# A change to a kernel

A Trainium2 kernel in Tile for eight cores. Each change is traced through the code before it is run; then its result is given, and at the end why.

## The inputs

From the reference program:

~~~python
D_MODEL = 2048
BATCH = 1
SEQ = 256
DEPTH = 2
DEC_BATCH = 1
DEC_SEQ = 512
PAST_LEN = 128
HEAD_DIM = 64
N_HEADS_TOTAL = D_MODEL // HEAD_DIM
H_C = N_HEADS_TOTAL // 4
H_A = (N_HEADS_TOTAL - H_C) // 2
H_B = N_HEADS_TOTAL - H_C - H_A
KV_A = H_A // 4
KV_B = H_B // 4
KV_C = H_C // 4
C_PATTERNS = ((128, 1), (512, 4), (2048, 16))
N_C_GROUPS = len(C_PATTERNS)
D_MIX = (H_A + H_B + H_C) * HEAD_DIM
BLOCK = 128
WIN_A = 128
GRID_W = 64
ROPE_THETA = 10000.0
T5_BUCKETS = 32
T5_MAX_DISTANCE = 1024
N_BIAS_HEADS = H_A + N_C_GROUPS * H_C
RMS_EPS = 1e-6
NEG_INF = -1e30
SPLIT_SIZES = (
    H_A * HEAD_DIM, KV_A * HEAD_DIM, KV_A * HEAD_DIM, H_A * HEAD_DIM,
    H_B * HEAD_DIM, KV_B * HEAD_DIM, KV_B * HEAD_DIM, H_B * HEAD_DIM,
    N_C_GROUPS * H_C * HEAD_DIM, N_C_GROUPS * KV_C * HEAD_DIM, N_C_GROUPS * KV_C * HEAD_DIM, H_C * HEAD_DIM,
)
D_IN_PROJ = sum(SPLIT_SIZES)
kernel_name = "hybrid_parallel_group_encoder"
_drawn_inputs = setup_float32
def setup_float32(seed: int = 0) -> dict:
    key = jax.random.key(0)
    ks = jax.random.split(key, 13)
    f32 = jnp.float32
    return {
        "x_prompt": jax.random.normal(ks[0], (BATCH, SEQ, D_MODEL), f32),
        "x_sample": jax.random.normal(ks[1], (DEC_BATCH, DEC_SEQ, D_MODEL), f32),
        "ln_g": 1.0 + 0.05 * jax.random.normal(ks[2], (DEPTH, D_MODEL), f32),
        "w_in": jax.random.normal(ks[3], (DEPTH, D_MODEL, D_IN_PROJ), f32) * D_MODEL ** -0.5,
        "q_norm_a": 1.0 + 0.05 * jax.random.normal(ks[4], (DEPTH, HEAD_DIM), f32),
        "k_norm_a": 1.0 + 0.05 * jax.random.normal(ks[5], (DEPTH, HEAD_DIM), f32),
        "sink_a": 0.5 * jax.random.normal(ks[6], (DEPTH, H_A), f32),
        "q_norm_b": 1.0 + 0.05 * jax.random.normal(ks[7], (DEPTH, HEAD_DIM), f32),
        "k_norm_b": 1.0 + 0.05 * jax.random.normal(ks[8], (DEPTH, HEAD_DIM), f32),
        "q_norm_c": 1.0 + 0.05 * jax.random.normal(ks[9], (DEPTH, HEAD_DIM), f32),
        "k_norm_c": 1.0 + 0.05 * jax.random.normal(ks[10], (DEPTH, HEAD_DIM), f32),
        "rel_bias": 0.1 * jax.random.normal(ks[11], (T5_BUCKETS, N_BIAS_HEADS), f32),
        "w_out": jax.random.normal(ks[12], (DEPTH, D_MIX, D_MODEL), f32) * D_MIX ** -0.5,
    }
def setup_float32(seed=0):
    import zlib
    import numpy as np
    out = dict(_drawn_inputs(seed))
    spreads = {}
    factors = {'ln_g': 6.004,
     'q_norm_a': 8.0,
     'k_norm_a': 8.0,
     'sink_a': 8.0,
     'q_norm_b': 8.0,
     'k_norm_b': 8.0,
     'q_norm_c': 8.0,
     'k_norm_c': 8.0,
     'rel_bias': 8.0}
    for name, (base, spread) in spreads.items():
        noise = np.random.default_rng([zlib.crc32(name.encode()), seed]).standard_normal(out[name].shape)
        drawn = base * np.exp(spread * noise) if base else spread * noise
        out[name] = jnp.asarray(drawn.astype(out[name].dtype))
    for name, factor in factors.items():
        out[name] = (out[name] * factor).astype(out[name].dtype)
    return out
def setup_inputs():
    return {k: jnp.asarray(v).astype(jnp.bfloat16) for k, v in setup_float32(0).items()}
~~~

## The kernel

This version passes the check below. Parts that the changes do not touch are left out, as marked.

~~~python
# ... lines 1 to 5 stand in the diff
import concourse.bass as bass
from concourse import mybir
dt = mybir.dt
ALU = mybir.AluOpType
ACTF = mybir.ActivationFunctionType
AX = mybir.AxisListType
F32, F32R, F16, BF = dt.float32, dt.float32r, dt.float16, dt.bfloat16
ALL = [list(range(8))]
EPS = 1e-6
NEG = -1e30
TOK = 768
NCH = 16
S_U2 = 1.0 / 64.0
S_MIX = 1.0 / 16.0
# ... lines 20 to 37 left out
def _consts():
    c = {}
    cols = []
    for d in range(-3, 4):
        for t in range(-WT, WT + 1):
            r = abs(4 * t + d)
            cols.append((4 * t + d, None if r <= 64 else (33 if r <= 128 else 32)))
    gc = [(4 * t, None if abs(t) <= 64 else 32) for t in range(-64, 65)]
    gc += [(4 * t, None if t % 4 == 0 else 32) for t in range(-127, 129)]
    c["oh"] = _onehot(cols, 34).astype(ml_dtypes.bfloat16)
    c["ohg"] = _onehot(gc, 34).astype(ml_dtypes.bfloat16)
# ... lines 49 to 90 left out
def kernel(tc, ins, outs):
# ... lines 92 to 98 left out
    cj = pid // 6
    half = within(pid - (pid // 2) * 2, 0, 1)
    ab_base = hi * 1920
    cst = {k: nc.inline_tensor(v, name="cst_" + k) for k, v in _consts().items()}
    cst = {k: (v.ap() if hasattr(v, "ap") and callable(v.ap) else v) for k, v in cst.items()}
    SB = tc.tile_pool(name="sb", bufs=1)
# ... lines 105 to 111 stand in the diff
        st = es_.enter_context(ST)
        nc.scalar.preload_act_table_set("natural_log_exp_and_others")
        id32 = sb.tile([128, 128], F32, name="id32", tag="id32")
        nc.sync.dma_start(out=id32[:], in_=cst["ident"][:, :])
        id16 = sb.tile([128, 128], F16, name="id16", tag="id16")
        idb = sb.tile([128, 128], BF, name="idb", tag="idb")
        nc.vector.tensor_copy(out=id16[:], in_=id32[:])
        nc.vector.tensor_copy(out=idb[:], in_=id32[:])
        xs = ins["x_prompt"].rearrange("o (i r) c -> r (o i) c", r=4), ins["x_sample"].rearrange("o (i r) c -> r (o i) c", r=4)
        XR = ins["x_prompt"].rearrange("o (i a b) c -> b (o i) a c", a=2, b=2), ins["x_sample"].rearrange("o (i r) c -> (o i) r c", r=4)
        glr = sb.tile([16, 128], BF, name="glr", tag="glr")
        nc.scalar.dma_start(out=glr[:], in_=ins["ln_g"][0].rearrange("(t p) -> t p", p=128))
        xn = []
        for c in range(2):
# ... lines 126 to 130 left out
            t = st.tile([128, 6, 1024], BF, name="xn", tag="xn", bufs=2)
# ... lines 132 to 137 left out
        nc.gpsimd.dma_start(out=flags[:], in_=cst["flags"][bass.ds(pid, 1), :, :].rearrange("o p f -> (o p) f"))
        rbs = sb.tile([34, 6], BF, name="rbs", tag="rbs")
        nc.gpsimd.dma_start(out=rbs[32:34, :], in_=cst["neg"][:, :])
        with nc.allow_non_contiguous_dma(reason="small"):
            nc.gpsimd.dma_start(out=rbs[0:32, 0:3], in_=ins["rel_bias"][:, bass.ds(rem * 3, 3)])
            for g in range(3):
                nc.gpsimd.dma_start(out=rbs[0:32, 3 + g:4 + g], in_=ins["rel_bias"][:, bass.ds(12 + 8 * g + pid, 1)])
        jf = sb.tile([128, 128], BF, name="jf", tag="jf")
        nc.sync.dma_start(out=jf[:], in_=cst["flip"][:, :])
        bo32 = wk.tile([128, 128], F32, name="bo32", tag="bo32", bufs=1)
        nc.sync.dma_start(out=bo32[:], in_=cst["bones"][:, :])
        j16 = sb.tile([128, 128], F16, name="j16", tag="j16")
        nc.gpsimd.tensor_copy(out=j16[:], in_=jf[:])
        nt = sb.tile([14, 128], BF, name="nt", tag="nt")
        for i, n in enumerate(("k_norm_a", "k_norm_b", "k_norm_c", "q_norm_a", "q_norm_b", "q_norm_c")):
            nc.gpsimd.dma_start(out=nt[2 * i:2 * i + 2, :].rearrange("l (d p) -> l d p", d=2), in_=ins[n][:, :].unsqueeze(1).to_broadcast([2, 2, 64]))
        nc.gpsimd.dma_start(out=nt[12:14, :], in_=ins["ln_g"][1][bass.ds(pid * 256, 256)].rearrange("(t p) -> t p", p=128))
        pg = px.tile([128, 16], BF, name="pg", tag="aux")
# ... lines 156 to 158 left out
        u1 = up.tile([128, NCH, TOK], F32R, name="u1", tag="u1", offset=0)
        ms4 = sb.tile([128, 6, 4], F32, name="ms4", tag="ms4")
        def xt_chunk(c):
            for k in range(4):
                kt = c * 4 + k
                if kt % 2:
                    ps = px.tile([128, TOK], BF, name="pst", tag="aux")
                else:
                    ps = pb.tile([128, TOK], BF, name="pst", tag="sc")
                for b in range(6):
                    nc.tensor.transpose(ps[:, b * 128:(b + 1) * 128], xn[c][:, b, k * 128:(k + 1) * 128], idb[:])
                if kt % 2:
                    nc.vector.tensor_scalar(out=u1[:, kt, :], in0=ps[:], scalar1=glf[:, kt:kt + 1], scalar2=None, op0=ALU.mult)
                else:
                    nc.scalar.activation(out=u1[:, kt, :], in_=ps[:], func=ACTF.Copy, scale=glf[:, kt:kt + 1])
        def xs_chunk(c):
            for b in range(6):
                if b % 3 == 1:
                    junk = st.tile([128, 512], BF, name="junkd", tag="junkd", bufs=2)
                    nc.vector.tensor_tensor_reduce(out=junk[:], in0=xn[c][:, b, :], in1=xn[c][:, b, :], scale=1.0, scalar=0.0, op0=ALU.mult, op1=ALU.add, accum_out=ms4[:, b, c:c + 1])
# ... lines 179 to 204 left out
        RT = []
        qgain, kgain = [], []
        kty = within(jj - cj, 0, 1)
        def rope_load(l):
            out = []
            for nm, N, gains in (("k", 384, kgain), ("q", TOK, qgain)):
                for cs, g in (("cos", 0), ("sin", 1)):
                    P = 64 if nm == "q" else 128
                    if l == 0:
                        t = sb.tile([128, N], F32, name=f"rt{nm}{cs}{l}", tag=f"rt{nm}{cs}")
                        b = t
                    else:
                        t = sb.tile([128, 2 * N], F16, name=f"rt{nm}{cs}{l}", tag=f"rt{nm}{cs}")
                        b = wk.tile([128, TOK], F32, name="rtb", tag="w768")
                    src = cst[cs][bass.ds(kty, 1), :, bass.ds(half * 384, 384)] if nm == "k" else cst[cs][bass.ds(hi, 1), 0:64, :]
                    nc.sync.dma_start(out=b[:P, :N], in_=src.rearrange("o p t -> (o p) t"))
                    out.append((t, b, P, N, gains, l, g))
            return out
        w_in, w_out = ins["w_in"], ins["w_out"]
        def load_w(l, hook=None):
# ... lines 225 to 242 left out
            def ld(i, eng):
                t = sb.tile([128, NCH, 128], BF, name=f"w{l}_{i}", tag="w", bufs=5)
                for d0, c0, n in pieces[i]:
                    eng.dma_start(out=t[:, :, d0:d0 + n], in_=W[:, :, bass.ds(c0, n)])
                wts[i] = t
            wo = sb.tile([128, 8, 2, 256], BF, name=f"wo{l}", tag="wo")
            ab = w_out[l][0:1536, bass.ds(pid * 256, 256)].rearrange("(r s) c -> s r c", s=192)
            cc_ = w_out[l][1536:2048, bass.ds(pid * 256, 256)].rearrange("(r s) c -> s r c", s=64)
            def ld_rest(i):
                if i < 3:
                    ld((4, 5, 7)[i], nc.sync)
                else:
                    nc.sync.dma_start(out=wo[:, :, 0, :], in_=ab[0:128])
                    nc.sync.dma_start(out=wo[0:64, :, 1, :], in_=ab[128:192])
                    nc.sync.dma_start(out=wo[64:128, :, 1, :], in_=cc_)
            for i in (0, 1, 2):
                ld(i, nc.sync)
            if hook is not None:
                RT.append(rope_load(0))
            ld(3, nc.sync)
# ... lines 263 to 271 stand in the diff
        def load_tables():
            with nc.allow_non_contiguous_dma(reason="small"):
                for l in range(2):
                    sk = sb.tile([128, 3], BF, name=f"skb{l}", tag=f"skb{l}")
                    nc.sync.dma_start(out=sk[:], in_=ins["sink_a"][l:l + 1, bass.ds(rem * 3, 3)].to_broadcast([128, 3]))
                    SKB.append(sk)
# ... lines 278 to 280 left out
            def win(o, P, D, J):
                v = LD[o:o + D * 256].rearrange("(o d j) -> o d j", o=1, j=256)[:, :, 0:J]
                a = list(list(x) for x in v.ap)
                return bass.AP(v.tensor, v.offset, [[1, P]] + a[1:])
# ... lines 285 to 294 left out
        weights = load_w(0, load_tables)
# ... lines 296 to 302 left out
        nc.vector.tensor_scalar(out=ones_s[:], in0=ones32[:], scalar1=1.0 / (16 * 2048), scalar2=None, op0=ALU.mult)
        pn = px.tile([128, 14], BF, name="pn", tag="aux")
# ... lines 305 to 307 left out
        def load_sinks():
            with nc.allow_non_contiguous_dma(reason="small"):
                for l in range(2):
                    sk = SKB[l]
                    s2 = sb.tile([128, 3], F32, name=f"sk{l}", tag=f"sk{l}")
                    nc.vector.tensor_scalar(out=s2[:], in0=sk[:], scalar1=flags[:, 0:1], scalar2=flags[:, 2:3], op0=ALU.mult, op1=ALU.add)
                    s3 = sb.tile([128, 3], F32, name=f"nsk{l}", tag=f"nsk{l}")
                    nc.vector.tensor_scalar(out=s3[:], in0=s2[:], scalar1=-1.0, scalar2=None, op0=ALU.mult)
                    sinks.append((s2, s3))
            gl2f = sb.tile([128, 2], F32, name="gl2f", tag="gl2f")
            nc.vector.tensor_scalar(out=gl2f[:], in0=nvf[:, 12:14], scalar1=S_U2, scalar2=None, op0=ALU.mult)
# ... lines 319 to 321 left out
        for l in range(2):
            nv = {n: nvf[:, 2 * i + l:2 * i + l + 1] for i, n in enumerate(("ka", "kb", "kc", "qa", "qb", "qc"))}
            ga = sb.tile([128, 2], F32, name=f"qg{l}", tag=f"qg{l}")
            t1 = wk.tile([128, 2], F32, name="t1", tag="tiny")
            nc.vector.tensor_scalar(out=t1[0:64, 0:1], in0=nv["qa"][0:64], scalar1=flags[0:64, 0:1], scalar2=-0.125, op0=ALU.mult, op1=ALU.mult)
            nc.vector.tensor_scalar(out=t1[0:64, 1:2], in0=nv["qb"][0:64], scalar1=flags[0:64, 1:2], scalar2=-0.125, op0=ALU.mult, op1=ALU.mult)
            nc.vector.tensor_tensor(out=ga[0:64, 0:1], in0=t1[0:64, 0:1], in1=t1[0:64, 1:2], op=ALU.add)
            nc.vector.tensor_scalar(out=ga[64:128, 0:1], in0=nv["qc"][64:128], scalar1=-0.125, scalar2=None, op0=ALU.mult)
            nc.vector.stream_shuffle(out=ga[:, 1:2], in_=ga[:, 0:1], mask=SWAP)
            qgain.append(ga)
            ka = sb.tile([128, 2], F32, name=f"kg{l}", tag=f"kg{l}")
            t3 = wk.tile([128, 3], F32, name="t3", tag="tiny3")
            for i, n in enumerate(("ka", "kb", "kc")):
                nc.vector.tensor_scalar(out=t3[:, i:i + 1], in0=nv[n], scalar1=flags[:, 3 + i:4 + i], scalar2=None, op0=ALU.mult)
            nc.vector.reduce_sum(out=ka[:, 0:1], in_=t3[:], axis=AX.X)
            nc.vector.stream_shuffle(out=ka[:, 1:2], in_=ka[:, 0:1], mask=SWAP)
            kgain.append(ka)
        def rope_scale(l, loaded, which):
            for t, b, P, N, gains, l_, gi in loaded[2 * which:2 * which + 2]:
                g = gains[l_][:, gi:gi + 1]
                nc.scalar.activation(out=t[:P, 0:N], in_=b[:P, :N], func=ACTF.Copy, scale=g[:P, :])
        def stats(pss, s):
# ... lines 344 to 347 left out
            for ps, a, b in pss:
                nc.vector.tensor_scalar(out=eb[:, a:b], in0=ps[0:1, :b - a], scalar1=EPS, scalar2=EPS * s * s, op0=ALU.add, op1=ALU.mult)
                nc.scalar.activation(out=rb[:, a:b], in_=ps[:, :b - a], func=ACTF.Ln, scale=s * s, bias=epb[:])
            nc.scalar.activation(out=rb[:], in_=rb[:], func=ACTF.Exp, scale=-0.5)
            return eb, rb
        def stats0():
            ms = sb.tile([128, 6], F32, name="ms", tag="ms")
            nc.vector.reduce_sum(out=ms[:], in_=ms4[:], axis=AX.X)
            dg = wk.tile([128, 6, 128], F32R, name="dg", tag="sqr")
            for b in range(6):
                nc.vector.tensor_scalar(out=dg[:, b, :], in0=id32[:], scalar1=ms[:, b:b + 1], scalar2=1.0 / 2048, op0=ALU.mult, op1=ALU.mult)
            pss = []
            for a, b in ((0, 256), (256, TOK)):
                ps = px.tile([128, 512], F32, name="msb", tag="aux")
                nc.tensor.matmul(ps[:, :b - a], onesr[:], dg[:, a // 128:b // 128, :].rearrange("p b t -> p (b t)"), start=True, stop=True)
                pss.append((ps, a, b))
# ... lines 364 to 366 left out
        late = es_.enter_context(tc.tile_pool(name="late", bufs=1, reuse_waits="tile"))
        xres = sb.tile([128, 2, TOK], F32, name="xres", tag="xres")
        def load_res():
            xo = wk.tile([128, 6, 256], BF, name="xo", tag="rr")
            cs = bass.ds(pid * 256, 256)
# ... lines 372 to 374 left out
            for t in range(2):
                ps = px.tile([128, TOK], BF, name="pst", tag="aux")
                for b in range(6):
                    nc.tensor.transpose(ps[:, b * 128:(b + 1) * 128], xo[:, b, t * 128:(t + 1) * 128], idb[:])
                nc.vector.tensor_copy(out=xres[:, t, :], in_=ps[:])
        def casts(l, wt, eng):
            if l:
                return lambda kt: wt[:, kt, :]
            wr = []
            for q in range(4):
                t = wk.tile([128, 4, 128], F32R, name="wr", tag="wr", bufs=5)
                eng.tensor_copy(out=t[:], in_=wt[:, q * 4:q * 4 + 4, :])
                wr.append(t)
# ... lines 388 to 394 stand in the diff
        def proj(l, wt, u, eng, lw=None):
# ... lines 396 to 402 stand in the diff
                        yield None
                yield (acc[:, :b - a], a, b)
        def chain(gens):
            prev = None
            for g in gens:
                for _ in range(5):
                    if prev is not None:
                        next(prev, None)
                    next(g)
                    yield
                if prev is not None:
                    drain(prev)
                prev = g
            for _ in prev:
                yield
        def drain(g):
            for _ in g:
                pass
        def rev(ap):
# ... lines 422 to 424 left out
            return bass.AP(v.tensor, v.offset + 127, a)
        def normed_g(l, pieces, ebrow, cosg, sing, dst, teng):
            N, P = TOK, 64
            RD = F32 if l == 0 else F16
            sq = wk.tile([128, TOK], F32R, name="sq", tag="sqr")
            raw = wk.tile([128, TOK], RD, name="raw", tag="w768")
            r = wk.tile([128, TOK], F32, name="r", tag="rr")
            def ssq(a, b):
                ps = px.tile([128, 512], F32, name="pss", tag="aux")
                nc.tensor.matmul(ps[:, :b - a], bones[:], sq[:, a:b], start=True, stop=False)
                nc.tensor.matmul(ps[:, :b - a], onesr[0:1, :], ebrow(a, b), start=False, stop=True)
                nc.scalar.activation(out=r[:, a:b], in_=ps[:, :b - a], func=ACTF.Ln)
            pend = None
            for piece in pieces:
# ... lines 439 to 441 left out
                if piece is not None:
                    ps, a, b = piece
                    nc.scalar.activation(out=sq[:, a:b], in_=ps, func=ACTF.Square)
                    nc.scalar.copy(out=raw[:, a:b], in_=ps)
                    pend = (a, b)
                yield
            ssq(*pend)
            yield
            r2 = r if l == 0 else wk.tile([128, TOK], F16, name="r2", tag="rr")
            t1 = wk.tile([128, TOK], RD, name="t1q", tag="w768")
            teng.tensor_tensor(out=t1[:P, :N], in0=raw[:P, :N], in1=cosg[:P, :N], op=ALU.mult)
            sh = wk.tile([128, TOK], RD, name="sh", tag="sqr")
            nc.vector.stream_shuffle(out=sh[:P, :N], in_=raw[:P, :N], mask=SWAP)
            nc.vector.tensor_tensor(out=sh[:P, :N], in0=sh[:P, :N], in1=sing[:P, :N], op=ALU.mult)
            nc.vector.tensor_tensor(out=t1[:P, :N], in0=t1[:P, :N], in1=sh[:P, :N], op=ALU.add)
            nc.scalar.activation(out=r2[:, :N], in_=r[:, :N], func=ACTF.Exp, scale=-0.5)
            yield
            blk = lambda ap: ap.rearrange("p (b c) -> p b c", c=128)
            nc.vector.tensor_tensor(out=rev(dst[:P]), in0=blk(t1[:P, :N]), in1=blk(r2[:P, :N]), op=ALU.mult)
            nc.vector.scalar_tensor_tensor(out=rev(dst[P:128]), in0=blk(raw[P:128, :N]), scalar=qgain[l][P:128, 0:1], in1=blk(r2[P:128, :N]), op0=ALU.mult, op1=ALU.mult)
# ... lines 462 to 468 stand in the diff
            QD = F32R if l == 0 else F16
            ckg, skg, cqg, sqg = [x[0] for x in rts]
            kA = sb.tile([128, 384], KD, name=f"kA{l}", tag="kA")
            kB = sb.tile([64, 384], KD, name=f"kB{l}", tag="kB")
            vA = sb.tile([128, 384], F16, name=f"vA{l}", tag="vA")
            vB = sb.tile([128, 384], F16, name=f"vB{l}", tag="vB")
            qt = [late.tile([128, TOK], QD, name=f"qt{i}_{l}", tag=f"qt{i}") for i in range(3)]
            sg = [late.tile([128, TOK], F16, name=f"sg{i}_{l}", tag=f"sg{i}") for i in range(2)]
            def do_q(i, ceng, teng, lw=None):
                return normed_g(l, proj(l, wts[3 + i], u, ceng, lw), lambda a, b: eb[0:1, a:b], cqg, sqg, qt[i][:], teng)
            def do_g(i, ceng):
                gr = wk.tile([128, TOK], F16, name="gr", tag="w768")
                for piece in proj(l, wts[6 + i], u, ceng):
                    if piece is not None:
# ... lines 483 to 498 stand in the diff
            TB = lambda i, r: fl(tab[:, 7 * i + 3 - r:7 * i + 7 - r, :])
            TP = lambda i, b: fl(tabp[:, 7 * i + 2 - 2 * b:7 * i + 6 - 2 * b, :])
            kd = dr.tile([8, 192, 384], KD, name=f"kd{l}", tag=f"kd{l}")
            vall = late.tile([128, 8, 576], F16, name=f"vall{l}", tag="vall")
            ET = mybir.EngineType
            with tc.collective(replica_groups=ALL, shared_outs=[kd[:], vall[:]], sems=2) as cc:
                with tc.manual_schedule(engines={ET.PE, ET.DVE, ET.Activation, ET.Pool}):
# ... lines 506 to 508 left out
                    pss, s_u = get_stats()
                    if l == 0:
                        rope_scale(l, rts, 0)
                    def kv_in(acc):
                        sq = wk.tile([128, TOK], F32R, name="sq", tag="sqr")
                        raw = wk.tile([128, TOK], KD, name="raw", tag="w768")
                        nc.scalar.activation(out=sq[:, 0:384], in_=acc, func=ACTF.Square)
                        nc.scalar.copy(out=raw[:, 0:384], in_=acc)
                        return sq, raw
                    def kv_rope(raw, P):
                        t1 = wk.tile([128, TOK], KD, name="t1q", tag="w768")
                        nc.vector.tensor_tensor(out=t1[:P, 0:384], in0=raw[:P, 0:384], in1=ckg[:P, 0:384], op=ALU.mult)
                        sh = wk.tile([128, TOK], KD, name="sh", tag="sqr")
                        nc.vector.stream_shuffle(out=sh[:P, 0:384], in_=raw[:P, 0:384], mask=SWAP)
                        nc.vector.tensor_tensor(out=sh[:P, 0:384], in0=sh[:P, 0:384], in1=skg[:P, 0:384], op=ALU.mult)
                        nc.vector.tensor_tensor(out=t1[:P, 0:384], in0=t1[:P, 0:384], in1=sh[:P, 0:384], op=ALU.add)
                        return t1
                    def kv_ssq(sq):
                        ps = px.tile([128, 512], F32, name="pss", tag="aux")
                        nc.tensor.matmul(ps[:, 0:384], bones[:], sq[:, 0:384], start=True, stop=False)
                        nc.tensor.matmul(ps[:, 0:384], onesr[0:1, :], eb[0:1, hsl], start=False, stop=True)
                        r = wk.tile([128, TOK], F32, name="r", tag="rr")
                        nc.scalar.activation(out=r[:, 0:384], in_=ps[:, 0:384], func=ACTF.Ln)
                        r2 = r if l == 0 else wk.tile([128, TOK], F16, name="r2", tag="rr")
                        nc.scalar.activation(out=r2[:, 0:384], in_=r[:, 0:384], func=ACTF.Exp, scale=-0.5)
# ... lines 534 to 536 left out
                    rbk = wk.tile([128, 384], F32, name="rbk", tag="rbk", bufs=1)
# ... lines 538 to 541 left out
                    t0 = kv_rope(raw0, 128)
                    nc.vector.tensor_tensor(out=kA[:], in0=t0[:, 0:384], in1=r0[:, 0:384], op=ALU.mult)
                    n = cc.remote_dma_broadcast_einops(kd[:, 0:128, :], kA[:], remote_sem=cc.sems[0], repeat="R p c -> S R p c")
                    sq1, raw1 = kv_in(a1)
                    q0g = do_q(0, None, nc.vector, lws[3])
                    r1 = kv_ssq(sq1)
                    next(q0g)
                    nc.vector.tensor_tensor(out=vB[64:128, :], in0=raw1[64:128, 0:384], in1=rbk[64:128, :], op=ALU.mult)
                    t1 = kv_rope(raw1, 64)
                    nc.vector.tensor_tensor(out=kB[:], in0=t1[:64, 0:384], in1=r1[:64, 0:384], op=ALU.mult)
                    n += cc.remote_dma_broadcast_einops(kd[:, 128:192, :], kB[:], remote_sem=cc.sems[0], repeat="R p c -> S R p c")
                    nc.vector.tensor_tensor(out=vA[:], in0=a2, in1=rbk[:], op=ALU.mult)
                    if l == 0:
                        rope_scale(l, rts, 1)
                    next(q0g)
                    next(q0g)
                    vs = sb.tile([128, 3, 192], F16, name=f"vs{l}", tag="vs")
                    pv = px.tile([128, 3, 192], F16, name="pv", tag="aux")
# ... lines 560 to 563 left out
                    nv_ = cc.remote_dma_broadcast_einops(vall[:], vs[:].rearrange("p a b -> p (a b)"), remote_sem=cc.sems[1], repeat="R p c -> S p R c")
                    if l == 0:
                        nc.gpsimd.tensor_copy(out=tabp[64:128, 0:27, :], in_=tab[64:128, 1:28, 0:64])
                        nc.gpsimd.tensor_copy(out=tabp[0:64], in_=tab[0:64, :, 64:128])
                        for b in range(2):
# ... lines 569 to 572 left out
                            TPC.append(t)
                    next(q0g)
                    next(q0g)
                    g0g = do_g(0, nc.vector)
                    for _ in range(5):
                        next(q0g, None)
                        next(g0g)
                    drain(q0g)
                cc.wait_inc(cc.sems[0], n, acquire=[kd[:]])
                cc.wait_inc(cc.sems[1], nv_, acquire=[vall[:]])
            ktt = late.tile([128, 3, TOK], QD, name=f"kt_{l}", tag="kt")
            kt = [ktt[:, i, :] for i in range(3)]
            V = late.tile([128, 6, 6, 64], F16, name=f"V{l}", tag="V")
            KB = ktt[:].bitcast(F32) if l == 0 else ktt[:]
            sdc = hi * 2 + 4
            for i in range(3):
                x64 = within((rem * 3 + i) // 4, 0, 2) * 64
# ... lines 590 to 599 stand in the diff
                    vsrc = vall[:, bass.ds(hi * 2 + h_, 1), :].rearrange("p o (b c) -> p (o b) c", c=192)
                    nc.gpsimd.tensor_copy(out=V[:, h_ * 3:h_ * 3 + 3, i, :], in_=vsrc[:, :, bass.ds(x64, 64)])
                vsrc = vall[:, bass.ds(sdc + h_, 1), :].rearrange("p o (b c d) -> p (o b) c d", c=3, d=64)
                nc.gpsimd.tensor_copy(out=V[:, h_ * 3:h_ * 3 + 3, 3:6, :], in_=vsrc)
            if l == 0:
                gl2f_.append(load_sinks())
            ev = [0]
            class Unit:
# ... lines 608 to 610 left out
                def A(self):
                    nq, pw, strips, nkb, vmap, ph, mt, qc0, snk, mix = self.a
                    self.p = wk.tile([128, 1024], F16, name="p", tag="p", bufs=4)
                    self.den = wk.tile([128, 2], F32, name="den", tag="den", bufs=8)
                    self.nm = wk.tile([128, 2], F32, name="nm", tag="nm", bufs=8)
                    self.same = sum(len(x[2]) for x in strips) != nq
                    if self.same:
                        m0 = wk.tile([128, 2], F32, name="m0", tag="m0", bufs=8)
                    exps = []
                    gi = 0
                    for si, (mms, bias, groups) in enumerate(strips):
                        s = pb.tile([128, 512], F32, name="s", tag="sc")
                        for c0, n, qb, i, ks in mms:
                            p0 = (i // 3) * 64
                            nc.tensor.matmul(s[:, c0:c0 + n], qt[i % 3][p0:p0 + 64, qb * 128:qb * 128 + 128], kt[i % 3][p0:p0 + 64, ks:ks + n], start=True, stop=True)
                        for (jq, c0, w, pc), bs in zip(groups, bias):
                            sv = s[:, c0:c0 + w]
                            if len(bs.shape) == 3:
                                sv = sv.rearrange("p (a b) -> p a b", a=bs.shape[1])
                            if self.same:
                                acc = m0[:, 0:1] if si == 0 else self.nm[:, 0:1]
                                init = -NEG if si == 0 else m0[:, 0:1]
                            else:
                                acc = self.nm[:, gi:gi + 1]
                                init = -NEG if snk is None else snk[1]
                            nc.vector.tensor_tensor_reduce(out=sv, in0=bs, in1=sv, scale=1.0, scalar=init, op0=ALU.add, op1=ALU.min, accum_out=acc)
                            exps.append((s, jq, c0, w, pc, gi))
                            gi += 1
                    for s, jq, c0, w, pc, g in exps:
                        nc.scalar.activation(out=self.p[:, pc:pc + w], in_=s[:, c0:c0 + w], func=ACTF.Exp, bias=self.nm[:, jq:jq + 1], scale=-1.0, accum_out=self.den[:, g:g + 1])
                    if snk is not None:
                        self.es = wk.tile([128, 2], F32, name="es", tag="es", bufs=8)
                        nc.scalar.activation(out=self.es[:, 0:nq], in_=self.nm[:, 0:nq], func=ACTF.Exp, bias=snk[0])
                def C(self):
                    nq, pw, strips, nkb, vmap, ph, mt, qc0, snk, mix = self.a
                    den = self.den
                    if snk is not None:
                        nc.vector.tensor_tensor(out=den[:, :nq], in0=den[:, :nq], in1=self.es[:, :nq], op=ALU.add)
                    elif self.same:
                        nc.vector.tensor_tensor(out=den[:, 0:1], in0=den[:, 0:1], in1=den[:, 1:2], op=ALU.add)
                    ri = wk.tile([128, 2], F32, name="ri", tag="ri", bufs=8)
                    nc.vector.reciprocal(out=ri[:, :nq], in_=den[:, :nq])
                    self.dg = wk.tile([128, 2, 128], F16, name="dgh", tag="dgh", bufs=3)
                    for jq in range(nq):
                        nc.vector.tensor_scalar(out=self.dg[:, jq, :], in0=j16[:], scalar1=ri[:, jq:jq + 1], scalar2=None, op0=ALU.mult)
                def D(self):
# ... lines 657 to 659 left out
                    self.pt = wk.tile([128, 6, 256], F16, name="pt", tag="pt", bufs=2)
                    per = 512 // Q
                    for k0 in range(0, nkb, per):
                        kn = min(per, nkb - k0)
                        pp = px.tile([128, 512], F32, name="pp", tag="aux")
# ... lines 665 to 674 left out
                def E(self):
                    nq, pw, strips, nkb, vmap, ph, mt, qc0, snk, mix = self.a
                    Q = nq * 128
                    y = px.tile([128, 256], F32, name="y", tag="aux")
                    nmm = len(vmap)
                    for m, (k, blk, slot, q0, q1) in enumerate(vmap):
                        nc.tensor.matmul(y[ph:ph + 64, q0:q1], V[:, blk, slot, :], self.pt[:, k, q0:q1], start=m == 0, stop=m == nmm - 1)
                    mc = qc0 - 256 if qc0 >= 256 else qc0
# ... lines 683 to 689 stand in the diff
                        if t < n:
                            units[t].A()
                        if 0 <= t - 1 < n:
                            units[t - 1].C()
                        if 0 <= t - 3 < n:
# ... lines 695 to 702 stand in the diff
                    Unit(2, 512, [([(0, 512, 2 + r, i, 256)], [TB(i, r)], [(r - 2 * pr, 0, 512, (r - 2 * pr) * 512)]) for r in (2 * pr, 2 * pr + 1)], 4,
                         [(k, 2 + k, i, 0, 256) for k in range(4)], (i % 2) * 64, i // 2, 256 + pr * 256, SK(i), mixS) for pr in range(2)]
            def ab_p(i):
                return Unit(2, 256, [([(b * 256, 256, b, i, 0) for b in range(2)], [TP(i, b) for b in range(2)], [(b, b * 256, 256, b * 256) for b in range(2)])], 2,
                     [(k, k, i, 0, 256) for k in range(2)], (i % 2) * 64, i // 2, 0, SK(i), mixP)
            def c_s(r, post=None):
# ... lines 709 to 714 left out
            mixS = late.tile([128, 2, 512], F16, name=f"mixS{l}", tag="mixS")
            mixP = late.tile([128, 2, 256], F16, name=f"mixP{l}", tag="mixP")
            mall = up.tile([128, 8, 2, TOK], F16, name=f"mall{l}", tag=f"mall{l}", offset=0)
            box = []
            cnt = []
            def send(k):
                def f():
                    cc = box[0]
                    out, src = ((mall[:, :, 0, 256:TOK], mixS[:, 0, :]), (mall[:, :, 1, 256:TOK], mixS[:, 1, :]), (mall[:, :, :, 0:256], mixP[:]))[k]
                    pat = "R p t -> S p R t" if k < 2 else "R p a t -> S p R a t"
                    cnt.append(cc.remote_dma_broadcast_einops(out, src, remote_sem=cc.sems[k], repeat=pat))
                return f
# ... lines 727 to 745 stand in the diff
        rope_scale(1, rts1, 1)
# ... lines 747 to 753 stand in the diff
            for pi, (c0, c1, mx_) in enumerate(SP):
                N = c1 - c0
# ... lines 756 to 764 stand in the diff
                        sq = wk.tile([128, 512], F32R, name="sq", tag="sqr")[:]
                    elif t == 0:
                        sq2 = wk.tile([128, 512], F32R, name="sq2", tag="w768")
                        sq = sq2[:, 0:256]
                    else:
# ... lines 770 to 787 stand in the diff
            pss = []
            for a, b in ((256, TOK), (0, 256)):
                ps = px.tile([128, 512], F32, name="msb", tag="aux")
# ... lines 791 to 812 stand in the diff
                cc.wait_inc(cc.sems[b], n, acquire=[oall[:, :, b, :]])
        for b in (2, 3, 4, 5, 0, 1):
            if b >= 2:
                nc.sync.dma_start(out=os_[1][b - 2].rearrange("i (s c) -> i s c", s=8), in_=oall[:, :, b, :])
            else:
                for rl in range(2):
                    nc.scalar.dma_start(out=os_[0][2 * b + rl].rearrange("i (s c) -> i s c", s=8), in_=oall[rl * 64:rl * 64 + 64, :, b, :])
~~~

## The check

Each version is built for the chip and then run in the instruction-level simulator with its race detector on. The run must end, and the outputs must be finite and agree with the reference within bounds. A version can fail by a data race, a semaphore race, a deadlock, NaN or inf, wrong values, a read of memory that it has not written, or a refusal by the build. The simulator fills memory that was never written with NaN and refuses most reads of bytes that still belong to an earlier tile. Tile gives a tile its slot at its first write; tiles of one tag take their slots in the order in which the code first writes them, while other ready work may be reordered; a deadlock over slots is found when the kernel is built.

## Change 1, to the kernel above

~~~diff
--- before.py
+++ after.py
@@ -1,5 +1,4 @@
 import contextlib
-import itertools
 import math
 import numpy as np
 import ml_dtypes
@@ -105,7 +104,7 @@
     UP = tc.tile_pool(name="up", bufs=1)
     ST = tc.tile_pool(name="st", bufs=1)
     WK = tc.tile_pool(name="wk", bufs=2)
-    PB = tc.tile_pool(name="pb", bufs=5, space=bass.MemoryType.PSUM)
+    PB = tc.tile_pool(name="pb", bufs=3, space=bass.MemoryType.PSUM)
     PX = tc.tile_pool(name="px", bufs=3, space=bass.MemoryType.PSUM)
     DR = tc.tile_pool(name="dr", bufs=1, space=bass.MemoryType.DRAM)
     with SB as sb, UP as up, WK as wk, PB as pb, PX as px, DR as dr, contextlib.ExitStack() as es_:
@@ -263,9 +262,6 @@
             if hook is not None:
                 hook()
             ld(6, nc.sync)
-            if l:
-                for i in range(4):
-                    ld_rest(i)
             return wts, wo, ld_rest
         TABS = []
         SKB = []
@@ -388,7 +384,7 @@
             return lambda kt: wr[kt // 4][:, kt % 4, :]
         def mm_kv(lw, u, k0=0, k1=NCH, acc=None):
             if acc is None:
-                acc = pb.tile([128, 512], F32, name="acc", tag="sc")
+                acc = pb.tile([128, 512], F32, name="acc", tag="acc", bufs=2)
             for kt in range(k0, k1):
                 nc.tensor.matmul(acc[:, 0:384], lw(kt), u[:, kt, bass.ds(half * 384, 384)], start=kt == 0, stop=kt == NCH - 1)
             return acc
@@ -396,7 +392,7 @@
             if lw is None:
                 lw = casts(l, wt, eng)
             for a, b in ((256, TOK), (0, 256)):
-                acc = pb.tile([128, 512], F32, name="acc", tag="sc")
+                acc = pb.tile([128, 512], F32, name="acc", tag="acc", bufs=2)
                 for kt in range(NCH):
                     nc.tensor.matmul(acc[:, :b - a], lw(kt), u[:, kt, a:b], start=kt == 0, stop=kt == NCH - 1)
                     if kt in ((5, 10) if a else (7,)):
@@ -462,7 +458,18 @@
             yield
         gl2f_ = []
         TPC = []
-        def layer(l, u, weights, get_stats, rts):
+        def early0(wo, mall, accs):
+            for t in range(2):
+                for r in range(8):
+                    nc.tensor.matmul(accs[t][:], wo[:, r, 0, t * 128:(t + 1) * 128], mall[:, r, 0, 256:TOK], start=r == 0, stop=False)
+                    if r % 4 == 3:
+                        yield
+        def early1(wo, mall, accs):
+            for b in range(4):
+                for r in range(8):
+                    nc.tensor.matmul(accs[b // 2][:, b % 2 * 256:b % 2 * 256 + 256], mall[:, r, 0, 256 + b * 128:384 + b * 128], wo[:, r, 0, :], start=r == 0 and b % 2 == 0, stop=False)
+                yield
+        def layer(l, u, weights, get_stats, rts, early):
             wts, wo, ld_rest = weights
             hsl = bass.ds(half * 384, 384)
             KD = F32 if l == 0 else F16
@@ -483,16 +490,14 @@
                         ps, a, b = piece
                         nc.vector.tensor_tensor(out=gr[:, a:b], in0=ps, in1=rb[:, a:b], op=ALU.mult)
                     yield
-                gc = wk.tile([128, TOK], F16, name="gc", tag="w768")
-                nc.vector.tensor_scalar(out=gc[:], in0=gr[:], scalar1=-40.0, scalar2=None, op0=ALU.max)
+                ge = wk.tile([128, TOK], F32, name="ge", tag="rr")
+                nc.vector.tensor_scalar(out=ge[:], in0=gr[:], scalar1=-40.0, scalar2=None, op0=ALU.max)
                 yield
-                ge = wk.tile([128, TOK], F32, name="ge", tag="rr")
-                nc.scalar.activation(out=ge[:], in_=gc[:], func=ACTF.Exp, scale=-1.0)
+                nc.scalar.activation(out=ge[:], in_=ge[:], func=ACTF.Exp, scale=-1.0)
                 nc.scalar.activation(out=ge[:], in_=ge[:], func=ACTF.Ln, bias=1.0)
-                gs = wk.tile([128, TOK], F16, name="gs", tag="rr")
-                nc.scalar.activation(out=gs[:], in_=ge[:], func=ACTF.Exp, scale=-1.0)
+                nc.scalar.activation(out=ge[:], in_=ge[:], func=ACTF.Exp, scale=-1.0)
                 yield
-                nc.vector.tensor_tensor(out=sg[i][:], in0=gr[:], in1=gs[:], op=ALU.mult)
+                nc.vector.tensor_tensor(out=sg[i][:], in0=gr[:], in1=ge[:], op=ALU.mult)
                 yield
             tab, tabp, tg, tgp = TABS
             fl = lambda ap: ap.rearrange("p a b -> p (a b)")
@@ -590,10 +595,9 @@
                 nc.sync.dma_start(out=KB[0:64, i, :].rearrange("p (h t) -> p h t", h=2), in_=kd[bass.ds(hi * 2, 2), bass.ds(x64, 64), :].rearrange("h r t -> r h t"))
             for h_ in range(2):
                 lk = nc.sync.dma_start(out=KB[64:128, :, h_ * 384:h_ * 384 + 384], in_=kd[bass.ds(sdc + h_, 1), :, :].rearrange("o (x r) t -> r (o x) t", x=3))
-            if l == 0:
-                with tc.issue_after(lk.ins if hasattr(lk, "ins") else lk):
-                    for i in range(4):
-                        ld_rest(i)
+            with tc.issue_after(lk.ins if hasattr(lk, "ins") else lk):
+                for i in range(4):
+                    ld_rest(i)
             for h_ in range(2):
                 for i in range(3):
                     x64 = within((rem * 3 + i) // 4, 0, 2) * 64
@@ -683,7 +687,7 @@
                     nc.vector.scalar_tensor_tensor(out=mix[ph:ph + 64, mt, mc:mc + Q], in0=y[ph:ph + 64, 0:Q], scalar=S_MIX, in1=sg[mt][ph:ph + 64, qc0:qc0 + Q], op0=ALU.mult, op1=ALU.mult)
                     if self.post is not None:
                         self.post()
-            def run_units(units, t0, t1, filler, nf):
+            def run_units(units, t0, t1, fillers):
                 n = len(units)
                 with tc.manual_schedule(engines={mybir.EngineType.PE, mybir.EngineType.DVE, mybir.EngineType.Activation}):
                     for t in range(t0, t1):
@@ -695,8 +699,9 @@
                             units[t - 3].E()
                         if 0 <= t - 2 < n:
                             units[t - 2].D()
-                        for _ in range(nf[t - t0]):
-                            next(filler, None)
+                        for gen, nf in fillers:
+                            for _ in range(nf[t - t0] if t - t0 < len(nf) else nf[-1]):
+                                next(gen, None)
             SK = lambda i: (sinks[l][0][:, i:i + 1], sinks[l][1][:, i:i + 1])
             def ab_s(i):
                 return [
@@ -727,19 +732,22 @@
             units = ab_s(0) + [ab_p(0)] + ab_s(1) + [ab_p(1)] + ab_s(2) + [c_s(r, send(1) if r == 3 else None) for r in range(4)] + [c_p(), ab_p(2)]
             units[-1].post = send(2)
             te = nc.gpsimd if l == 0 else nc.vector
-            f = itertools.chain(g0g, chain([do_q(1, nc.gpsimd, te), do_q(2, nc.gpsimd, te), do_g(1, nc.gpsimd)]))
-            run_units(units, 0, 8, f, (3, 3, 5, 3, 3, 2, 1, 1))
-            with tc.manual_schedule(engines={mybir.EngineType.PE, mybir.EngineType.DVE, mybir.EngineType.Activation}):
-                drain(f)
+            f = chain([do_q(1, nc.gpsimd, te), do_q(2, nc.gpsimd, te), do_g(1, nc.gpsimd)])
+            run_units(units, 0, 8, [(g0g, (1,)), (f, (0, 3, 5, 3, 2, 2, 1, 1) if l == 0 else (3, 3, 2, 3, 2, 2, 1, 1))])
             with tc.collective(replica_groups=ALL, shared_outs=[mall[:]], sems=3) as cc:
                 box.append(cc)
                 units[5].post = send(0)
-                run_units(units, 8, len(units) + 3, None, (0,) * 16)
+                run_units(units, 8, 11, [(f, (2,))])
                 cc.wait_inc(cc.sems[0], cnt[0], acquire=[mall[:, :, 0, 256:TOK]])
+                accs = [pb.tile([128, 512], F32, name="acc", tag="acc", bufs=2) for _ in range(2)]
+                ef = early(wo, mall, accs)
+                run_units(units, 11, len(units) + 3, [(ef, (1,))])
+                with tc.manual_schedule(engines={mybir.EngineType.PE}):
+                    drain(ef)
                 cc.wait_inc(cc.sems[1], cnt[1], acquire=[mall[:, :, 1, 256:TOK]])
                 cc.wait_inc(cc.sems[2], cnt[2], acquire=[mall[:, :, :, 0:256]])
-            return wo, mall
-        wo, mall = layer(0, u1, weights, stats0, RT[0])
+            return wo, mall, accs
+        wo, mall, accs = layer(0, u1, weights, stats0, RT[0], early0)
         load_res()
         rts1 = rope_load(1)
         rope_scale(1, rts1, 0)
@@ -747,7 +755,7 @@
         weights1 = load_w(1)
         u2 = up.tile([128, 8, 2, TOK], F16, name="u2", tag="u2", offset=24576)
         pall = wk.tile([128, TOK], F32, name="pall", tag="w768")
-        with tc.collective(replica_groups=ALL, shared_outs=[u2[:], pall[:]], sems=2) as cc:
+        with tc.collective(replica_groups=ALL, shared_outs=[u2[:], pall[:]], sems=3) as cc:
             ns = []
             SP = ((256, TOK, "mixS"), (0, 256, "mixP"))
             ul, sqs = [], []
@@ -756,9 +764,14 @@
                 u2l = late.tile([128, 2, N], F16, name=f"u2l{pi}", tag=mx_)
                 ul.append(u2l)
                 for t in range(2):
-                    acc = pb.tile([128, 512], F32, name="acc", tag="sc")
-                    for k in range(16):
-                        nc.tensor.matmul(acc[:, :N], wo[:, k // 2, k % 2, t * 128:(t + 1) * 128], mall[:, k // 2, k % 2, c0:c1], start=k == 0, stop=k == 15)
+                    if pi == 0:
+                        acc = accs[t]
+                        for r in range(8):
+                            nc.tensor.matmul(acc[:], wo[:, r, 1, t * 128:(t + 1) * 128], mall[:, r, 1, c0:c1], start=False, stop=r == 7)
+                    else:
+                        acc = px.tile([128, 512], F32, name="accp", tag="aux")
+                        for k in range(16):
+                            nc.tensor.matmul(acc[:, :N], wo[:, k // 2, k % 2, t * 128:(t + 1) * 128], mall[:, k // 2, k % 2, c0:c1], start=k == 0, stop=k == 15)
                     nc.vector.scalar_tensor_tensor(out=xres[:, t, c0:c1], in0=acc[:, :N], scalar=1.0 / S_MIX, in1=xres[:, t, c0:c1], op0=ALU.mult, op1=ALU.add)
                     nc.scalar.activation(out=u2l[:, t, :], in_=xres[:, t, c0:c1], func=ACTF.Copy, scale=gl2f_[0][:, t:t + 1])
                     if pi == 0:
@@ -770,18 +783,19 @@
                         sq = sq2[:, 256:512]
                     nc.vector.tensor_tensor(out=sq[:, :N], in0=xres[:, t, c0:c1], in1=xres[:, t, c0:c1], op=ALU.mult)
                     sqs.append(sq)
+                n = cc.remote_dma_broadcast_einops(u2[:, :, :, c0:c1], u2l[:], remote_sem=cc.sems[pi], repeat="R p a t -> S p R a t")
+                ns.append((n, c0, c1))
+            part = wk.tile([16, TOK], F32, name="part", tag="rr")
             for pi, (c0, c1, mx_) in enumerate(SP):
                 N = c1 - c0
-                part = wk.tile([16, 512], F32, name="part", tag="rr")
                 ps = px.tile([128, 512], F32, name="pss", tag="aux")
                 for t in range(2):
                     nc.tensor.matmul(ps[:, :N], onesr[:], sqs[2 * pi + t][:, :N], start=t == 0, stop=t == 1)
-                nc.vector.tensor_copy(out=part[:, :N], in_=ps[0:16, :N])
-                n = cc.remote_dma_broadcast_einops(u2[:, :, :, c0:c1], ul[pi][:], remote_sem=cc.sems[pi], repeat="R p a t -> S p R a t")
-                n += cc.remote_dma_broadcast_einops(pall[:, c0:c1], part[:, :N], remote_sem=cc.sems[pi], repeat="R p c -> S (R p) c")
-                ns.append((n, c0, c1))
+                nc.vector.tensor_copy(out=part[:, c0:c1], in_=ps[0:16, :N])
+            n2 = cc.remote_dma_broadcast_einops(pall[:], part[:], remote_sem=cc.sems[2], repeat="R p c -> S (R p) c")
             for pi, (n, c0, c1) in enumerate(ns):
-                cc.wait_inc(cc.sems[pi], n, acquire=[u2[:, :, :, c0:c1], pall[:, c0:c1]])
+                cc.wait_inc(cc.sems[pi], n, acquire=[u2[:, :, :, c0:c1]])
+            cc.wait_inc(cc.sems[2], n2, acquire=[pall[:]])
         def stats1():
             pallr = wk.tile([128, TOK], F32R, name="pallr", tag="sqr")
             nc.vector.tensor_copy(out=pallr[:], in_=pall[:])
@@ -791,22 +805,29 @@
                 nc.tensor.matmul(ps[:, :b - a], ones_s[:], pallr[:, a:b], start=True, stop=True)
                 pss.append((ps, a, b))
             return pss, S_U2
-        wo, mall = layer(1, u2[:].rearrange("p r a t -> p (r a) t"), weights1, stats1, rts1)
+        wo, mall, accs = layer(1, u2[:].rearrange("p r a t -> p (r a) t"), weights1, stats1, rts1, early1)
         oall = up.tile([128, 8, 6, 256], BF, name="oall", tag="oall", offset=24576)
         os_ = outs[0].rearrange("o (i r) c -> r (o i) c", r=4), outs[1].rearrange("o (i r) c -> r (o i) c", r=4)
         xf = late.tile([128, 6, 256], BF, name="xf", tag="kt")
         with tc.collective(replica_groups=ALL, shared_outs=[oall[:]], sems=6) as cc:
             ns = []
             for b in (2, 3, 4, 5, 0, 1):
-                ps = px.tile([128, 256], F32, name="pso", tag="aux")
-                for k in range(16):
-                    nc.tensor.matmul(ps[:], mall[:, k // 2, k % 2, b * 128:(b + 1) * 128], wo[:, k // 2, k % 2, :], start=k == 0, stop=k == 15)
+                if b >= 2:
+                    ps = accs[(b - 2) // 2][:, b % 2 * 256:b % 2 * 256 + 256]
+                    if b % 2 == 0:
+                        for b2 in (b, b + 1):
+                            for r in range(8):
+                                nc.tensor.matmul(accs[(b - 2) // 2][:, b2 % 2 * 256:b2 % 2 * 256 + 256], mall[:, r, 1, b2 * 128:(b2 + 1) * 128], wo[:, r, 1, :], start=False, stop=r == 7 and b2 > b)
+                else:
+                    ps = px.tile([128, 256], F32, name="pso", tag="aux")[:]
+                    for k in range(16):
+                        nc.tensor.matmul(ps, mall[:, k // 2, k % 2, b * 128:(b + 1) * 128], wo[:, k // 2, k % 2, :], start=k == 0, stop=k == 15)
                 xt = px.tile([128, 256], F32, name="xt", tag="aux")
                 for t in range(2):
                     nc.tensor.transpose(xt[:, t * 128:(t + 1) * 128], xres[:, t, b * 128:(b + 1) * 128], id32[:])
                 xs_ = wk.tile([128, 256], F32, name="xs_", tag="rr")
                 nc.scalar.copy(out=xs_[:], in_=xt[:])
-                nc.vector.scalar_tensor_tensor(out=xf[:, b, :], in0=ps[:], scalar=1.0 / S_MIX, in1=xs_[:], op0=ALU.mult, op1=ALU.add)
+                nc.vector.scalar_tensor_tensor(out=xf[:, b, :], in0=ps, scalar=1.0 / S_MIX, in1=xs_[:], op0=ALU.mult, op1=ALU.add)
                 n = cc.remote_dma_broadcast_einops(oall[:, :, b, :], xf[:, b, :], remote_sem=cc.sems[b], repeat="R p c -> S p R c")
                 ns.append((b, n))
             for b, n in ns:
~~~

### Trace

1. The diff in order.
 - `itertools` import goes.
 - `PB` 5 to 3; `mm_kv` and `proj` accumulators move from tag `sc` to tag `acc`, `bufs=2`.
 - `load_w(1)` no longer runs `ld_rest`; `layer` runs it for both layers behind `lk`.
 - New generators `early0`, `early1`; `layer` takes `early`.
 - `do_g`: `gc`, `gs` vanish; `ge` (F32, tag `rr`) is used in place.
 - `run_units` takes a list of (generator, counts); `drain(f)` is gone.
 - In the mall collective: the wait on `sems[0]` comes early, `accs` are allocated, early matmuls run.
 - Middle section: `accs` finished for `pi == 0`, `accp` in `px`; `part` becomes one tile, `pall` gets `sems[2]`.
 - Output: b ≥ 2 finishes in `accs` halves.

2. PSUM banks. `sc` 3 + `acc` 2 + `aux` 3 = 8 banks; the Trainium skill's PSUM page gives 8 per partition. Exactly full, and every tile is at most 2 KiB.

3. Is `sc` with 3 slots enough for `Unit.A`? All strips get an `s` tile before the exps. With `same`, `den[:, 0:1] + den[:, 1:2]` means two strips; without it `nm` has two columns, so at most two groups. Two live tiles against three slots; the next unit's tiles wait only on exps written earlier in the code. Closes.

4. Are two `acc` slots enough in the kv part? `a0`, `a1`, `a2` existed. Printed order: `kv_in(a1)`, then the first `next(q0g)` writes q0's accumulator, then `vA` reads `a2`. At that point `a2` and q0's acc are live: two. Could all three kv sums be open in K pieces (`k0`, `k1`)? In layer 0 each `casts` needs four `wr` tiles of five slots, so a third weight's first chunk would be the ninth tile and needs four earlier releases; three-way chunk interleaving was already impossible there. The calls themselves (lines 506 to 508, 534 to 541) are left out; whether `a2` is started ahead of `kv_in(a0)` with the stats matmuls between cannot be read.

5. Without `drain(f)`, does `f` finish in time? `proj` yields 2 Nones + piece, 1 None + piece: 5. `normed_g` yields 5 + 3 = 8 and writes `dst` on its 8th next; `do_g` likewise writes `sg` on its 8th. In `chain`, q1 takes steps 1–5 and finishes at step 8; q2 takes 6–10, finishing at 13; g1 takes 11–15, then 16, 17, 18.
 Layer 0 totals after t = 0..7: 0, 3, 8, 11, 13, 15, 16, 17. Layer 1: 3, 6, 8, 11, 13, 15, 16, 17. Then 2 each at t = 8, 9, 10: 23.
 - `qt[1]` (step 8) is ready after t=2; unit 3 (`ab_s(1)`) calls A at t=3.
 - `qt[2]` (step 13) after t=4; unit 6 calls A at t=6.
 - `sg[1]` (step 18) at t=8; unit 6 (i=2, mt=1) calls E at t=9, before that trip's filler, so t=8 is what matters: 19 steps.
 - `sg[0]`: g0g has had 5 nexts; t = 0, 1, 2 give the 6th, 7th, 8th. Unit 0's E is at t=3.
 All reads find their bytes written; the 23 nexts exceed the 18 yields, so nothing is left undone.

6. `mall0` sits at offset 0 on top of `u1`, and `f` now runs on inside the mall collective. Can a remote write hit `u1` bytes still being read? The matmuls reading `u` end at step 15; step 17 is reached by t=7, before `tc.collective` opens. The steps inside it touch only `gr`, `ge`, `sg`. `u1`'s last reader is recorded before the overlay. In layer 1, `mall1` is 24576 bytes at 0 and `u2` starts at 24576.

7. Slots of `rr` and `w768` with g0g now interleaved with `f`, layer 1. `ge` is written at t=0, last read at t=2 by g0g, which stands first in the filler list. q1's `r` comes at t=1 and `r2` at step 7, t=2, after that read: two slots suffice. `gr` + q1's `raw` fill `w768`; `t1q` at step 7 comes after `gr`'s last read. In layer 0, q1 starts at t=1 and reaches step 7 at t=2 too. g1's `ge` (step 16) follows q2's last use (step 13). No displaced tile has a later reader.

8. In-place `ge`: DVE max from F16 into F32 SBUF, three ACT passes, DVE product with `gr` into F16. Legal operands, and same-tile dependencies order them.

9. `ld_rest(1)`: `do_q(1)`, `do_q(2)`, `do_g(1)` evaluate `wts[4]`, `[5]`, `[7]` after it; kv, q0 and g0 use 0, 1, 2, 3, 6, loaded by `load_w`. `wo1` reuses `wo0`'s slot, whose last matmuls precede in the code. `early1` reads `wo1` later still.

10. Early wait. `send(0)` is `units[5].post`, E at t=8, so `cnt[0]` exists. It covers `mixS[:, 0, :]`, filled by units 0, 1, 3, 4; unit 4's E is at t=7. `send(1)` runs at t=14 and `send(2)` at t=16, in that order in `cnt`. Every core sends 0 before its PE meets early matmuls at t=11, so no core's wait depends on a peer's later work. Early matmuls read only `mall[:, r, 0, 256:TOK]`, the acquired region; later sends write other regions.

11. Are the split accumulations right? `early0`: start at r=0 over the full 512 columns, 8 matmuls, then 8 with plane 1, stop at r=7: sixteen terms, the same pairs as the old k loop. `early1`: `accs[0]` gets b=0 with start, then b=1 without. Does b=1 add onto stale sums? The PSUM page says a first matmul with the flag clears the bits of the whole bank over the written quadrants, M=128 here, so columns 256–511 have clear bits and are overwritten; b=0's columns are not cleared again. Output b=2: finishes halves 0 and 1 from columns 256.. and 384..; b=4 uses `accs[1]`. Indices agree.

12. Bank conflict at the output: both halves are finished before DVE reads half b; b+1 issues no matmul into that bank. Tile orders the read behind PE in any case. `in0=ps` is PSUM, `in1=xs_` SBUF: one PSUM input.

13. Slots of `accs`: first written at t=11, f's last accumulator read was at step 15. Layer 0's are read by `pi == 0` before layer 1's `mm_kv` takes the tag.

14. `part` [16, 768] is filled in both column ranges before the single broadcast; `pall` has its own semaphore and acquire, and `pallr` reads it afterwards. `sems=3` matches indices 0–2. `sqs` live tiles: two in `sqr`, `sq2` beside `pall` in `w768`.

15. Weighing. The riskiest new access is the overlay of `mall0` on `u1` with `f` unfinished; the 17 steps by t=7 against a last matmul at 15 close it. The half-bank start flag closes by the zero-region rule. What remains open is the kv order in the hidden lines with two `acc` slots, which would show as a deadlock at build. Nothing printed fails; a pass is forecast.

Verdict before the run: it passes the check (chance of passing: 77 in 100).

### Result

The version passed the check.

## Why change 1 passed

A near version deadlocked:

~~~text
concourse.bass_interp.DeadlockException: Deadlock detected!
Tile raw_1929 (needed by I-1949, InstTensorCopy from kernel.py::441) is waiting for a slot of tag 'w768' of pool 'wk' (bufs=2); all of that tag's slots are held by gc_1926, gr_1831.
If the tiles on a line above must be live at the same time, raise bufs= for their tag or give some of them another tag.
Core 0, ins I-1959, InstActivation from kernel.py::646 deadlocked waiting for instruction I-1949, InstTensorCopy from kernel.py::441 to start in instruction I-1959
Core 0, ins I-1960, InstActivation from kernel.py::646 deadlocked waiting for instruction I-1959, InstActivation from kernel.py::646 to start in instruction I-1960
[cut]
~~~

From that version to this one (the hunks that bear on the fault; one other is left out):

~~~diff
--- before.py
+++ after.py
@@ -468,5 +468,5 @@
             for b in range(4):
                 for r in range(8):
-                    nc.tensor.matmul(accs[b // 2][:, b % 2 * 256:b % 2 * 256 + 256], mall[:, r, 0, 256 + b * 128:384 + b * 128], wo[:, r, 0, :], start=r == 0, stop=False)
+                    nc.tensor.matmul(accs[b // 2][:, b % 2 * 256:b % 2 * 256 + 256], mall[:, r, 0, 256 + b * 128:384 + b * 128], wo[:, r, 0, :], start=r == 0 and b % 2 == 0, stop=False)
                 yield
         def layer(l, u, weights, get_stats, rts, early):
@@ -491,14 +491,12 @@
                         nc.vector.tensor_tensor(out=gr[:, a:b], in0=ps, in1=rb[:, a:b], op=ALU.mult)
                     yield
-                gc = wk.tile([128, TOK], F16, name="gc", tag="w768")
-                nc.vector.tensor_scalar(out=gc[:], in0=gr[:], scalar1=-40.0, scalar2=None, op0=ALU.max)
+                ge = wk.tile([128, TOK], F32, name="ge", tag="rr")
+                nc.vector.tensor_scalar(out=ge[:], in0=gr[:], scalar1=-40.0, scalar2=None, op0=ALU.max)
                 yield
-                ge = wk.tile([128, TOK], F32, name="ge", tag="rr")
-                nc.scalar.activation(out=ge[:], in_=gc[:], func=ACTF.Exp, scale=-1.0)
+                nc.scalar.activation(out=ge[:], in_=ge[:], func=ACTF.Exp, scale=-1.0)
                 nc.scalar.activation(out=ge[:], in_=ge[:], func=ACTF.Ln, bias=1.0)
-                gs = wk.tile([128, TOK], F16, name="gs", tag="rr")
-                nc.scalar.activation(out=gs[:], in_=ge[:], func=ACTF.Exp, scale=-1.0)
+                nc.scalar.activation(out=ge[:], in_=ge[:], func=ACTF.Exp, scale=-1.0)
                 yield
-                nc.vector.tensor_tensor(out=sg[i][:], in0=gr[:], in1=gs[:], op=ALU.mult)
+                nc.vector.tensor_tensor(out=sg[i][:], in0=gr[:], in1=ge[:], op=ALU.mult)
                 yield
             tab, tabp, tg, tgp = TABS
~~~

The place most likely to break was tag `w768` of pool `wk`, with two slots, once `g0g` advances between steps of `f` rather than ahead of it. In the near version `do_g` held two tiles of that tag at once: `gr`, read last by the product into `sg[i]`, and `gc`, written one yield later. The message says exactly this: `raw` "is waiting for a slot of tag 'w768'", held by `gc_1926, gr_1831`. `raw` comes from `normed_g`, whose `nc.scalar.copy(out=raw[:, a:b], in_=ps)` was written while both were live.

The passing version has no `gc`. `ge = wk.tile([128, TOK], F32, name="ge", tag="rr")` takes the max and all three activations in place, so `do_g` holds one `w768` slot and one `rr` slot. In layer 1, q1's `raw` takes the second `w768` slot beside `gr`; `t1q` comes at q1's step 7, in the trip t=2, where `g0g`, first in the list, has already written the product that reads `gr` last. The rule, two slots per tag and a wait until a holder is released, is in the message and `bufs=2`.

The shared-bank start flag also changed between the versions; no run printed isolates it.

On a chip. No chip run of this version is shown, and a pass in the simulator leaves that open.

The trace in hindsight. The forecast was right. Steps 7 and 8 decided it: step 7 counts `gr` plus `raw` in `w768` and shows `gr` released before `t1q`.

Step 10, "Every core sends 0 before its PE meets early matmuls at t=11", holds: unit 5's E runs at t=8. `wait_inc` itself holds no engine here; later uses of the acquired buffer wait.

Step 4 rested on the left-out kv lines, and the pass settles its doubt about two `acc` slots. Step 11's bank rule is sound: `start=r == 0 and b % 2 == 0` flags only the first group of each bank.

To carry over. When generators that share a pool tag are interleaved differently, count the live tiles of that tag at each trip against `bufs`, including short-lived intermediates such as `gc`. Where two accumulation groups are open at once in one PSUM bank and the same quadrants, check that only the first carries the start flag.
